# A change to a kernel

A Trainium2 kernel in raw Bass. Each change is traced through the code before it is run; then its result is given, and at the end why.

## The inputs

From the reference program:

~~~python
D_MODEL = 1024
BATCH = 1
SEQ = 512
DEPTH = 1
CHUNK = 64
Q_BLOCK = 128
EPS = 1e-6
DIFF_HEADS = 8
DIFF_DH = 64
DIFF_W = DIFF_HEADS * 2 * DIFF_DH
CH_HEADS = 8
CH_DH = 64
CH_W = CH_HEADS * CH_DH
CH_LEFT = 8
REL_CLIP = 128
PEER_HEADS = 8
PEER_NKEYS = 128
PEER_NEXP = PEER_NKEYS * PEER_NKEYS
PEER_DKEY = 128
PEER_TOPK = 16
PEER_BLOCK = 128
IN_SIZES = (DIFF_W, DIFF_W, DIFF_W, CH_W, CH_W, CH_W, D_MODEL, D_MODEL)
IN_COLS = sum(IN_SIZES)
IN_SPLITS = tuple(int(s) for s in np.cumsum(IN_SIZES)[:-1])
DEPTH_2 = 2
N_META = 16
N_MIXERS = 3
LEAD_PAD = (-N_META) % CHUNK
RMS_EPS = 1e-6
D_FF = 4 * D_MODEL
GDN_QK_HEADS = 8
GDN_V_HEADS = 16
GDN_HEAD_DIM = 128
GDN_CONV = 4
GDN_QK_DIM = GDN_QK_HEADS * GDN_HEAD_DIM
GDN_V_DIM = GDN_V_HEADS * GDN_HEAD_DIM
GDN_CONV_DIM = 2 * GDN_QK_DIM + GDN_V_DIM
GDN_IN = GDN_CONV_DIM + GDN_V_DIM + 2 * GDN_V_HEADS
MLSTM_HEADS = 8
MLSTM_QK_DIM = D_MODEL // 2
MLSTM_V_DIM = D_MODEL
MLSTM_DQK = MLSTM_QK_DIM // MLSTM_HEADS
def setup_inputs(seed=0):
    out = dict(first_inputs(seed))
    for name, value in second_inputs(seed + 1).items():
        if name != "x":
            out[name + "_2"] = value
    return out
def setup_inputs(seed=0):
    import zlib
    import numpy as np
    out = dict(_drawn_inputs(seed))
    spreads = {}
    factors = {'b_gate': 8.0,
     'diff_lk1': 2.774,
     'diff_lq2': 2.903,
     'diff_subln_w': 4.244,
     'chunk_rel_bias': 6.502,
     'norm2_w': 8.0,
     'peer_u': 2.943,
     'gdn_norm_2': 4.399,
     'mlstm_norm_2': 27.931,
     'ffn_norm_2': 3.299}
    for name, (base, spread) in spreads.items():
        noise = np.random.default_rng([zlib.crc32(name.encode()), seed]).standard_normal(out[name].shape)
        drawn = base * np.exp(spread * noise) if base else spread * noise
        out[name] = jnp.asarray(drawn.astype(out[name].dtype))
    for name, factor in factors.items():
        out[name] = (out[name] * factor).astype(out[name].dtype)
    return out
~~~

## The kernel

This version passes the check below. Parts that the changes do not touch are left out, as marked.

~~~python
from contextlib import ExitStack
import math
import numpy as np
import concourse.bass as bass
from concourse import mybir
ALU = mybir.AluOpType
ACT = mybir.ActivationFunctionType
F32 = mybir.dt.float32
F32R = mybir.dt.float32r
U32 = mybir.dt.uint32
AX = mybir.AxisListType.X
NEG = -1.0e30
# ... lines 13 to 22 left out
SHARED = dict(
    mdec="dec", mqk="kk", mvt="vtr", mkt="ktr", mo="so", msn="sn", if_mm="ba_mm", mdup_mm="dup_mm",
    mcum="cum", mdd="dd", mw="attn", mke="ke", mst="st", mog="og", mlp="lpd", mnum="r",
    mdup="dup", ml_exp="dec_exp", ml_in="gdn_in", mec="ec", mdd_exp="dd_exp", mbv="vd", mn="vn", mden="o",
# ... lines 27 to 32 stand in the diff
    def __init__(self, nc, ctx):
        self.nc, self.ctx = nc, ctx
# ... lines 35 to 40 left out
    def count(self, name, key, by, engine):
        sem = SHARED.get(name, name)
        assert self.giver.setdefault(sem, engine) == engine, (name, key, engine, self.giver[sem])
        assert (name, key) not in self.value, (name, key)
        self.total[sem] = self.total.get(sem, 0) + by
        self.value[name, key] = self.total[sem]
class Issued:
    def __init__(self, engine, ins, by):
        self.engine, self.ins, self.by = engine, ins, by
    def then_inc(self, name, *key):
        s = self.engine.signals
        if self.ins is None:
            s.count(name, key, self.by, self.engine.name)
        else:
            self.ins.then_inc(s.sem(name), self.by)
class Engine:
# ... lines 57 to 59 left out
    def wait_ge(self, name, *key):
        if self.q is None:
            return
        v = self.signals.value[name, key]
        sem = SHARED.get(name, name)
        if v > self.seen.get(sem, 0):
            self.q.wait_ge(self.signals.sem(sem), v)
            self.seen[sem] = v
    def mm(self, out, l, r, start=True, stop=True):
        return Issued(self, self.q and self.q.matmul(out, l, r, start=start, stop=stop), 1)
    def tr(self, out, in_, ident):
        return Issued(self, self.q and self.q.transpose(out, in_, ident), 1)
    def act(self, out, in_, func, bias=None, scale=1.0, accum=None):
        if self.q is None:
            return Issued(self, None, 1)
        kw = dict(scale=scale)
        if bias is not None:
            kw["bias"] = bias
        if accum is not None:
            kw["accum_out"] = accum
        if func in (ACT.Exp, ACT.Ln):
            if self.table != EXP_AND_LN:
                self.nc.add_instruction(mybir.InstLoadActFuncSet(
                    act_func_set_id=EXP_AND_LN, name=self.nc.get_next_instruction_name(),
                    engine=mybir.EngineType.Activation))
            self.table = EXP_AND_LN
        elif func in (ACT.Silu, ACT.Gelu, ACT.Sigmoid, ACT.Tanh):
            self.table = None
        return Issued(self, self.q.activation(out, in_, func, **kw), 1)
    def copy(self, out, in_):
        return self.act(out, in_, ACT.Copy)
    def tt(self, out, a, b, op):
        return Issued(self, self.q and self.q.tensor_tensor(out, a, b, op), 1)
# ... lines 93 to 98 left out
    def stt(self, out, a, s, b, op0, op1):
        return Issued(self, self.q and self.q.scalar_tensor_tensor(
            out=out, in0=a, scalar=s, in1=b, op0=op0, op1=op1), 1)
# ... lines 102 to 106 left out
        return Issued(self, self.q and self.q.tensor_reduce(out=out, in_=in_, op=op, axis=AX), 1)
# ... lines 108 to 111 left out
    def match_replace(self, out, vals, in_):
        return Issued(self, self.q and self.q.match_replace(
            out=out, in_to_replace=vals, in_values=in_, imm_value=-3.0e38), 1)
    def scan(self, out, a, b):
# ... lines 116 to 121 stand in the diff
        return Issued(self, self.q and self.q.scalar_tensor_tensor(
            out=out, in0=a, scalar=1.0, in1=b, op0=ALU.mult, op1=ALU.mult, accum_out=total), 1)
    def gather(self, out, rows, in_):
        return Issued(self, self.q and self.q.indirect_dma_start(
            out, None, in_, bass.IndirectOffsetOnAxis(ap=rows, axis=0)), 16)
    def dma(self, out, in_):
        return Issued(self, self.q and self.q.dma_start(out, in_), 16)
class Ring:
    def __init__(self, bufs, last=None, given=()):
        self.bufs, self.at, self.slot, self.before = bufs, {}, {}, {}
        self.free = [(j, tuple(given)) for j in range(len(bufs))]
        self.last = last
    def can(self, below=99):
        return any(j < below for j, _ in self.free)
    def take(self, key, below=99):
        assert self.can(below), ("no buffer has been given back", key)
        assert key not in self.at, key
        n = next(n for n, (j, _) in enumerate(self.free) if j < below)
        j, given = self.free.pop(n)
        self.at[key], self.slot[key], self.before[key] = self.bufs[j], j, given
        if self.last is not None:
            self.before[key] = self.last.get(self.bufs[j], ())
        return self.bufs[j]
    def give(self, key, *given):
        j = self.slot[key]
        self.free.append((j, given))
        if self.last is not None:
            self.last[self.bufs[j]] = given
def clear(engine, ring, key):
    for signal in ring.before[key]:
        engine.wait_ge(*signal)
    return ring.at[key]
def weave(main, side):
    for k in side:
        for _ in range(k):
            next(main, None)
    for _ in main:
# ... lines 159 to 162 left out
        live.sort(key=lambda s: (s[0] / s[3], s[1]))
# ... lines 164 to 231 left out
CONST_SMALL = ["ident", "mask", "lev0", "lev1", "lev2", "lev3", "lev4", "lev5", "iota"]
# ... lines 233 to 237 left out
        self.pieces = pieces
# ... lines 239 to 245 stand in the diff
        base_at = (nc.sbuf_base + 63) // 64 * 64
        NCOL = (nc.sbuf_usable_end - base_at) // 4 - 64
        ctx.enter_context(nc.sbuf_tensor("slab", [128, NCOL + 16], F32))
        PS = [ctx.enter_context(nc.psum_tensor(f"bank{i}", [128, 512], F32))[:, :] for i in range(8)]
        top = [0]
        n_alloc = [0]
        def alloc(name, *dims, dt=F32):
            n = int(np.prod(dims))
            o = top[0]
            top[0] += n
            assert top[0] <= NCOL, (name, top[0], NCOL)
            n_alloc[0] += 1
            a = nc.alloc_sbuf_tensor_at(f"{name}_{n_alloc[0]}", [128, n], dt, offset=base_at + 4 * o,
                                        align_bytes=4)[:, :]
            if len(dims) == 2:
                return a.rearrange("p (a b) -> p a b", a=dims[0])
            if len(dims) == 3:
                return a.rearrange("p (a b c) -> p a b c", a=dims[0], b=dims[1])
            return a
# ... lines 265 to 267 left out
        def do(kind, *args):
            ORDER.append((kind, args))
# ... lines 270 to 283 left out
        def send():
# ... lines 285 to 350 left out
        CST = alloc("cst", 9, 128)
        CS = {n: CST[:, i, :] for i, n in enumerate(CONST_SMALL)}
        CB_ = alloc("cols", 210)
        ROWP = alloc("rows", 8)
        IDENT = CS["ident"]
# ... lines 356 to 362 left out
        SQ = Ring([alloc("sq", 512) for _ in range(2)])
# ... lines 364 to 370 left out
        PA = banks(3, 4, 5, 6, 7)
# ... lines 372 to 374 left out
        def rms(key, ring, parts, n, scale, needs=()):
# ... lines 376 to 715 left out
        ROW_STEPS = []
# ... lines 717 to 720 left out
        def used(n):
            kind, k = ROW_STEPS[n]
            return ("dot", k) if kind == "u" else ("rsum", k)
        def rows(first, last):
# ... lines 725 to 729 left out
            for n in range(first, last):
# ... lines 731 to 733 left out
                kind, k = ROW_STEPS[n]
# ... lines 735 to 948 left out
        def three(ap, g):
            return ap[:, 3 * g:3 * g + 3, :]
        def b3(c128):
            return c128.unsqueeze(1).to_broadcast([128, 3, 128])
        def four(ap, g):
            return three(ap, g).rearrange("p c (h i) -> p c h i", h=2)
        def ps3(ps):
            return ps[:, 0:384].rearrange("p (c x) -> p c x", c=3)
# ... lines 957 to 961 left out
        RB = alloc("rb", 9, 64)[0:16]
        CUM = alloc("cum", 9, 64)[0:16]
        BC = alloc("bc", 9, 8)
        NBE = alloc("nbe", 9, 8)
# ... lines 966 to 973 stand in the diff
        XC = Ring([alloc("xc", 532) for _ in range(1)])
# ... lines 975 to 978 left out
        KD2 = alloc("xr", 9, 128)
        XR = Ring([three(KD2, g) for g in range(3)])
        RO = Ring([alloc("ro", 384) for _ in range(2)])
        BB, TA = alloc("bb", 9, 128), alloc("ta", 9, 128)
        work = top[0]
        RR = [alloc("rr", 9, 64)[0:16] for _ in range(3)]
        DUP = Ring([alloc("dup", 9, 2, 64)[0:16] for _ in range(2)])
        RST = alloc("rst", 576)[0:16]
        NA = alloc("na", 2)
        end = top[0]
# ... lines 989 to 994 stand in the diff
        def gates_gdn():
            do("gdn_load")
            do("gdn_zero")
            yield 1
            for n in range(2):
                for hf in range(2):
                    PA.take(("ba", n, hf))
                    PA.give(("ba", n, hf), ("ba", n, hf))
                    do("ba", n, hf)
                    yield 1
# ... lines 1005 to 1010 stand in the diff
                PA.take(("dup", n))
                do("gdn_dup", n)
                DUP.give(n, ("dup_mm", n))
# ... lines 1014 to 1019 stand in the diff
            def step():
# ... lines 1021 to 1107 left out
                    sums_part("ffn0", *x)
                OX.give(p, ("dense", g))
# ... lines 1110 to 1146 stand in the diff
                    PA.take(("x", p, lv, g))
                    XR.take((p, lv, g))
                    do("level_x", p, lv, g)
# ... lines 1150 to 1158 stand in the diff
                    XR.give((p, lv, g), ("tmm", p, lv, g))
                    yield 1
# ... lines 1161 to 1194 left out
        def scan_gdn(p):
            ST.take(p)
            for c in range(9):
# ... lines 1198 to 1214 left out
                PA.give(("so", p, c), ("o", p, c))
                if c < 8:
                    for d in range(2):
# ... lines 1218 to 1229 stand in the diff
            if 0 <= t - 3 < 8:
# ... lines 1231 to 1233 left out
        for t in range(11):
            streams = [(dense_gdn(t), 64 * (t < 8) + 32 * (2 <= t < 10) + 32 * (t > 2))]
# ... lines 1236 to 1242 stand in the diff
        ffn(0)
# ... lines 1244 to 1264 left out
        gates_done = (("mdup", 2, 1),)
# ... lines 1266 to 1440 left out
        for t in range(6):
            streams = [(dense_ml(t), 64 * (t < 4) + 32 * (1 <= t < 5) + 32 * (t > 1))]
# ... lines 1443 to 1450 left out
        def program(e, steps):
            for kind, args in ORDER:
                if kind in steps:
                    steps[kind](*args)
        def scratch_of(g):
            return scratch[g]
        def row_bcast(pe, row, h0, g, ps):
            v = ps[:, 0:384].rearrange("p (c h i) -> p c h i", c=3, h=2)
            nh = row.shape[0]
            for d in range(2):
                i = pe.mm(v[:, :, d, :], IDENT[0:nh, h0 + d:h0 + d + 1].to_broadcast([nh, 128]),
                          row[:, 3 * g:3 * g + 3, :])
            return i
        def cols_of(src, lv, o):
            b = 1 << lv
            return src.rearrange("p (m r) -> p m r", r=2 * b)[:, :, o:o + b]
        def pe_program(pe):
# ... lines 1468 to 1570 left out
            def onehot(tb, q8):
# ... lines 1572 to 1574 left out
                for q in range(2):
# ... lines 1576 to 1578 left out
                    i.then_inc("ohmm", tb, q8, q)
            def ba(n, hf):
# ... lines 1581 to 1590 left out
            def gdn_dup(n):
                ps = PS[clear(pe, PA, ("dup", n))]
                pe.wait_ge("dupx", n, 1)
                d = DUP.at[n].rearrange("p c d i -> p c (d i)")
# ... lines 1595 to 1619 stand in the diff
                    i = pe.tr(ps[:, n * 128:(n + 1) * 128], flat_pair(VD.at[p])[:, 3 * g + n, :], IDENT)
                i.then_inc("vtr", p, g)
            def keys_out(p, g):
                ps = PS[clear(pe, PA, ("ke", p, g))]
# ... lines 1624 to 1635 stand in the diff
                if lv == 1:
                    pe.wait_ge("ta0", p, g)
                else:
                    pe.wait_ge("ta", p, lv - 1, g)
                for n in range(3):
                    i = pe.mm(ps[:, n * 128:(n + 1) * 128], BB[:, 3 * g + n, :], TA[:, 3 * g + n, :])
                i.then_inc("xmm", p, lv, g)
# ... lines 1643 to 1662 stand in the diff
                for d in range(2):
                    i = pe.mm(ps[d * 64:d * 64 + 64, 0:128], KS.at[p][:, c, :], ST.at[p][:, d, :])
                i.then_inc("ksm", p, c)
            def scan_v(p, c):
# ... lines 1667 to 1669 left out
                else:
                    pe.wait_ge("bv", p, 0)
                pe.wait_ge("tb", p, 5, c // 3)
                pe.mm(ps[:, 0:128], TB.at[p][:, c, :],
                      RC.at[p, c] if c else flat_pair(VD.at[p])[:, 0, :]).then_inc("vnm", p, c)
            def scan_s(p, c):
# ... lines 1676 to 1678 left out
                pe.wait_ge("attn", p, c // 3)
                i = pe.mm(po[:, 0:128], vn, DD.at[p][:, c, :], True, c == 0)
                if c:
                    pe.wait_ge("qe", p, c // 3)
# ... lines 1683 to 1731 left out
            def ml_state(p, c):
# ... lines 1733 to 1737 left out
                pe.mm(ps[:, 128:256], KE1.at[p][:, c, :], ONES).then_inc("msn", p, c)
            def ml_scan(p, c):
# ... lines 1740 to 1746 left out
                bv, dd, ec = BV1.at[p][:, c, :], DD1.at[p][:, c, :], EC1.at[p][:, c, :]
                for x, o in ((bv, 0), (ONES, 128)):
                    i = pe.mm(ps[:, o:o + 128], x, dd, True, c == 0)
                    if c:
                        i = pe.mm(ps[:, o:o + 128], ST1.at[p, c][:, o:o + 128], ec, False, True)
                i.then_inc("mo", p, c)
            program(pe, dict(
# ... lines 1754 to 1760 stand in the diff
            def fence(i):
# ... lines 1762 to 1767 left out
            def split(n):
# ... lines 1769 to 1773 left out
                for k in range(0, 8, s.parts):
                    dv.wait_ge("w_hi", n, k)
                    dv.tt(lo[:, k:k + s.parts, :], raw[:, k:k + s.parts, :], hi[:, k:k + s.parts, :].bitcast(F32),
                          ALU.subtract).then_inc("w_lo_dv", n, k)
# ... lines 1778 to 2013 left out
            def gdn_exp():
                dv.wait_ge("dup", 0, 1)
                dv.wait_ge("dec_exp", 2)
                dv.stt(NBE, NBE, -1.0, BC, ALU.mult, ALU.mult).then_inc("nbe", 0)
            def conv(p, n):
# ... lines 2019 to 2022 left out
                dv.ts(yc, xc[:, 3:531], col("conv", 4 * blk + 3), None, ALU.mult).then_inc("conv", p, n, 3)
                for s in (2, 1, 0):
                    dv.wait_ge("conv", p, n, s + 1)
                    dv.stt(yc, xc[:, s:s + 528], col("conv", 4 * blk + s), yc, ALU.mult, ALU.add).then_inc(
                        "conv", p, n, s)
            def l2(p, n):
# ... lines 2029 to 2031 left out
                dv.wait_ge("rinv", "l2", p, n, 1)
                dv.wait_ge("gz", 16)
                dv.stt(dst[:, 0, 48:64], yc[:, 0:16], sc, r[:, 0:16], ALU.mult, ALU.mult).then_inc("qk", p, n, 0)
# ... lines 2035 to 2067 stand in the diff
            def level_x(p, lv, g):
                x = clear(dv, XR, (p, lv, g))
                dv.wait_ge("xmm", p, lv, g)
# ... lines 2071 to 2087 stand in the diff
                dv.wait_ge("bv", p, c // 3)
                dv.stt(rc, PS[PA.at["ks", p, c]][:, 0:128], NBE[:, c, p:p + 1], flat_pair(VD.at[p])[:, c, :],
                       ALU.mult, ALU.add).then_inc("r", p, c)
            def scan_s(p, c):
# ... lines 2092 to 2096 left out
                for d in range(2):
# ... lines 2098 to 2101 left out
                    else:
                        dv.stt(st[:, d, :], st[:, d, :], LB[:, c, 2 * p + d:2 * p + d + 1], ps,
                               ALU.mult, ALU.add).then_inc("st", p, c, d)
            def gdn_gate(p, g):
# ... lines 2106 to 2111 left out
            def gdn_split(p, e):
# ... lines 2113 to 2140 left out
            def ml_decay(p, g):
                dd = clear(dv, DD1, p)
# ... lines 2143 to 2147 left out
            def ml_pairs(p, g):
                dd, ke = DD1.at[p], clear(dv, KE1, p)
# ... lines 2150 to 2165 left out
            def ml_div(p, g):
# ... lines 2167 to 2170 left out
                dv.recip(three(den, g), three(den, g)).then_inc("mdv", p, g, 1)
                dv.wait_ge("mdv", p, g, 1)
                dv.tt(three(v2, g), three(v2, g), three(den, g), ALU.mult).then_inc("mnum", p, g)
# ... lines 2174 to 2180 left out
            def ml_split(p, e):
                oh, ol = OX1.at[p]
                dv.wait_ge("mogh", p, e)
                dv.tt(ol[:, e, :], ZM.at[p][:, e, 48:576], oh[:, e, :].bitcast(F32), ALU.subtract).then_inc(
                    "mogl", p, e)
            program(dv, dict(
                fence=fence, constants=constants, split=split, norm=norm, resid=resid, lam=lam, scores=scores,
                weigh=weigh, att_split=att_split, gated=gated, merge=merge, top16=top16, pairs=pairs, picked=picked,
# ... lines 2189 to 2196 stand in the diff
        def ac_program(ac):
# ... lines 2198 to 2201 left out
            def constants():
                ac.dma(CB_, X["cols"][:, :]).then_inc("const", 0)
                ac.dma(ROWP[0:16, 0:4], X["rows"][:, :]).then_inc("const", 1)
                ac.dma(CST, X["cst"].rearrange("p (a b) -> p a b", a=9)).then_inc("const", 2)
                ac.dma(H[:, :, 0:16], X["meta"].rearrange("p (k t) -> p k t", k=8)).then_inc("meta", 0)
                ac.wait_ge("ones", 1)
            def split(n):
# ... lines 2209 to 2211 left out
                ac.wait_ge(f"raw{RAWR.slot[n]}", n)
                for k in range(0, 8, s.parts):
                    ac.copy(hi[:, k:k + s.parts, :], raw[:, k:k + s.parts, :]).then_inc("w_hi", n, k)
# ... lines 2215 to 2248 left out
            def x_load():
# ... lines 2250 to 2380 left out
            def ba(n, hf):
# ... lines 2382 to 2401 left out
            def gdn_dup(n):
                ac.wait_ge("dup_mm", n)
                to_cols(PS[PA.at["dup", n]], 16, (BC, CC, LC, None)[n], LB if n == 3 else None, "dup", n)
            def gdn_exp():
# ... lines 2406 to 2409 left out
            def gdn_take(p, n, hf):
# ... lines 2411 to 2414 left out
                if n < 4:
                    xc = clear(ac, XC, (p, n))
                    ac.wait_ge("dense", g)
                    ac.copy(xc[:, 3 + a:3 + b], ps).then_inc("gdn_in", p, n, hf)
# ... lines 2419 to 2422 left out
            def conv_v(p, n):
                vb, yc = clear(ac, VD, p), YC.at[p, n]
                ac.wait_ge("conv", p, n, 0)
# ... lines 2426 to 2428 left out
            def conv_qk(p, n):
                yc = YC.at[p, n]
# ... lines 2431 to 2447 stand in the diff
                ac.copy(vn, PS[PA.at["vn", p, c]][:, 0:128]).then_inc("vn", p, c)
            def gdn_split(p, e):
                oh, _ = clear(ac, OX, p)
                ac.wait_ge("og", p, 2, 1)
                ac.copy(oh[:, e, :], ZG.at[p][:, e, 48:576]).then_inc("ogh", p, e)
            def scan_s(p, c):
                ac.wait_ge("so", p, c)
                ac.copy(flat_pair(VD.at[p])[:, c, :], PS[PA.at["so", p, c]][:, 0:128]).then_inc("o", p, c)
            def gw_load():
                ac.dma(GWT, X["w_if"].rearrange("p (k f) -> p k f", k=8)).then_inc("if_w", 0)
            def ml_load():
                ac.dma(RST1, X["reset"][0:8, :]).then_inc("mrst", 0)
            def gw_split():
                ac.wait_ge("if_w", 0)
                ac.copy(GWH, GWT).then_inc("gwh", 0)
# ... lines 2463 to 2500 left out
            def ml_decay(p, g):
                ec = clear(ac, EC1, p)
                ac.wait_ge("mdec", p, g)
                ac.act(three(ec, g), ps3(PS[PA.at["mdec", p, g]]), ACT.Exp).then_inc("mec", p, g)
            def ml_pairs(p, g):
                dd, bv = DD1.at[p], clear(ac, BV1, p)
                ac.wait_ge("mddm", p, g)
                ac.act(three(dd, g), three(dd, g), ACT.Exp).then_inc("mdd_exp", p, g)
                ac.wait_ge("mvt", p, g)
                ac.copy(three(bv, g), ps3(PS[PA.at["mvt", p, g]])).then_inc("mbv", p, g)
            def ml_scan(p, c):
# ... lines 2512 to 2514 left out
                ac.copy(flat_pair(VD1.at[p])[:, c, :], ps[:, 0:128]).then_inc("mn", p, c)
                ac.act(den[:, c, :], ps[:, 128:256], ACT.Abs).then_inc("mden", p, c)
            def ml_split(p, e):
                oh, _ = clear(ac, OX1, p)
                ac.wait_ge("mog", p, 2, 1)
                ac.copy(oh[:, e, :], ZM.at[p][:, e, 48:576]).then_inc("mogh", p, e)
            program(ac, dict(
                fence=fence, constants=constants, split=split, rms_sum=rms_sum, rms_squares=rms_squares, rms_part=rms_part, rms_inv=rms_inv, norm=norm, x_load=x_load, meta_in=meta_in, lam=lam, att_copy=att_copy,
                att_vt=att_vt, exps=exps, transp=transp, att_out=att_out, att_split=att_split, gate=gate,
# ... lines 2524 to 2531 stand in the diff
            def fence(i):
# ... lines 2533 to 2539 left out
            def split(n):
# ... lines 2541 to 2545 left out
                for k in range(0, 8, s.parts):
                    po.wait_ge("w_hi", n, k)
                    po.tt(lo[:, k:k + s.parts, :], raw[:, k:k + s.parts, :], hi[:, k:k + s.parts, :].bitcast(F32),
                          ALU.subtract).then_inc("w_lo_po", n, k)
# ... lines 2550 to 2556 left out
            def row(n):
                kind, k = ROW_STEPS[n]
# ... lines 2559 to 2567 left out
            def gdn_dup(n):
# ... lines 2569 to 2576 left out
                po.wait_ge("ba", 0, 1)
                if n:
                    po.wait_ge("cum", 0)
                for x in range(2):
                    po.tcopy(d[:, :, x, :], (RB, CUM, RR[0], RR[2])[n]).then_inc("dupx", n, x)
            def gdn_zero():
# ... lines 2583 to 2589 left out
            def keys_twice(p):
                if p:
                    po.wait_ge("tmm", p - 1, 5, 2)
                po.wait_ge("qk", p, 1, 1)
# ... lines 2594 to 2609 stand in the diff
                po.wait_ge("m", p, 0, g)
                po.tt(three(tb, g), b3(IDENT), three(tb, g), ALU.subtract).then_inc("tb0", p, g)
            def times_z(key):
# ... lines 2613 to 2644 left out
            def ml_decay(p, g):
                q2, dd, ec = flat_pair(QD1.at[p]), DD1.at[p], EC1.at[p]
                po.wait_ge("mdd", p, g, 0)
                po.tt(three(dd, g), three(dd, g), b3(CS["mask"]), ALU.add).then_inc("mddm", p, g)
                po.wait_ge("mec", p, g)
                po.wait_ge("ml_in", p, 0, 1, 1)
# ... lines 2651 to 2657 stand in the diff
                s = SLABS[n]
                buf = clear(sp, RAWR, n)
                sp.dma(buf, X[s.name][s.i]).then_inc(f"raw{RAWR.slot[n]}", n)
            def g_load(g):
                gj = clear(sp, GJ, g)
                for signal in g_done:
                    sp.wait_ge(*signal)
                sp.dma(gj.rearrange("p b j t -> p b (j t)"), scratch_of(g)).then_inc(f"gj{GJ.slot[g]}", g)
            def fetch(g):
                fs = clear(sp, FS, g)
# ... lines 2668 to 2673 stand in the diff
                sp.wait_ge("out", 0)
            def x_load():
                for n in (0, 2):
                    sp.dma(H[:, 2 * n:2 * n + 2, 16:528], X["x"].rearrange("p (k t) -> p k t", k=8)[
                        :, 2 * n:2 * n + 2, :]).then_inc(f"x_in{n}", 0)
# ... lines 2679 to 2685 stand in the diff
        block = ctx.enter_context(nc.Block())
        block.sync(lambda e: sp_program(Engine("sp", nc, signals, e)))
# ... lines 2688 to 2691 left out
def kernel(**inputs):
    import concourse.bacc as bacc
    from concourse.bass_utils import run_bass_kernel_spmd as run
    I = {k: np.asarray(v) for k, v in inputs.items()}
# ... lines 2696 to 2707 left out
    conv = I["gdn_conv_2"][0]
# ... lines 2709 to 2714 left out
    rows = np.zeros((16, 4), np.float32)
# ... lines 2716 to 2751 left out
    X = {n: nc.dram_tensor("in_" + n, a.shape, F32, kind="ExternalInput").ap() for n, a in arr.items()}
# ... lines 2753 to 2759 stand in the diff
~~~

## The check

Each version is built for the chip and then run in the instruction-level simulator with its race detector on. The run must end, and the outputs must be finite and agree with the reference within bounds. A version can fail by a data race, a semaphore race, a deadlock, NaN or inf, wrong values, a read of memory that it has not written, or a refusal by the build. The simulator fills memory that was never written with NaN and refuses most reads of bytes that still belong to an earlier tile.

## Change 1, to the kernel above

~~~diff
--- before.py
+++ after.py
@@ -27,6 +27,7 @@
     mz="gz", mrr="rr", mdupx="dupx", mddm="ddm", mqe="qe", mrz="rz", mrst="rst", if_w="ba_w", gwh="bah", gwl="bal")
 SHARED.update(oh="xh", mh="xh", ogh="xh", mogh="xh", ol="xl", ml="xl", ogl="xl", mogl="xl", gmax="gsum", gsub="gsum")
 SHARED["if"] = "ba"
+SHARED.update(rows0="gj0", rows1="gj1", beta0="fs0", beta1="fs1", rows_out="g_out0", ecum="ba")
 SHARED.update(dot="eq", rw="eq", rsum="eq", row_add="eq", list="eq", xt_mm="tk", row_tr="tk", xt="gexp", rgelu="gexp",
               x_in0="gj0", x_in2="gj1", lq="fs0", nd="fs1", x_in1="spill0", x_in3="spill1", ab="eq", abf="eq", cand="eq", if_f="eq", picked="eq", top_c="eq")
 class Signals:
@@ -116,6 +117,8 @@
         return Issued(self, self.q and self.q.tensor_tensor_scan(out, a, b, 0.0, ALU.mult, ALU.add), 1)
     def mset(self, out, v):
         return Issued(self, self.q and self.q.memset(out, v), 1)
+    def squares(self, out, in_):
+        return Issued(self, self.q and self.q.transpose(out, in_), 1)
     def drain(self):
         return Issued(self, self.q and self.q.drain(), 1)
     def dot(self, out, a, b, total):
@@ -239,7 +242,7 @@
 class Slab:
     def __init__(self, name, i):
         self.name, self.i = name, i
-def build(nc, X, out, scratch, scratch2):
+def build(nc, X, out, scratch, scratch2, scratch3):
     ctx = ExitStack()
     with ctx:
         signals = Signals(nc, ctx)
@@ -966,8 +969,9 @@
         CC = alloc("cc", 9, 8)
         LC = alloc("lc", 9, 8)
         LB = alloc("lb", 9, 16)
-        QS = Ring([alloc("q", 9, 64) for _ in range(2)])
-        KS = Ring([alloc("k", 9, 64) for _ in range(3)])
+        QK = alloc("qk", 5, 9, 64)
+        QS = Ring([QK[:, i, :, :] for i in (1, 3)])
+        KS = Ring([QK[:, i, :, :] for i in (0, 2, 4)])
         VD = Ring([alloc("vd", 9, 2, 64) for _ in range(3)])
         ZG = Ring([alloc("z", 2, 576)])
         OX = Ring([alloc2("og", 2, 528)])
@@ -989,6 +993,14 @@
         top[0] = work
         gates_done = (("dup", 3, 1), ("nbe", 0))
         QE, DD, TB, KE = (Ring([alloc(n, 9, 128) for _ in range(2)], given=gates_done) for n in ("qe", "dd", "tb", "ke"))
+        for pair in range(8):
+            QE.at[pair], DD.at[pair] = QE.bufs[pair % 2], DD.bufs[pair % 2]
+        def rows_in(p, g):
+            do("rows_in", p, g)
+        def beta_in(m):
+            if m < 24:
+                SQ.take(("beta", m // 3, m % 3))
+                do("beta_in", m // 3, m % 3)
         assert top[0] >= end
         PJ = {}
         out_ready = set()
@@ -1005,6 +1017,7 @@
             do("gdn_softplus")
             yield 2
             do("gdn_decay")
+            do("rows_out")
             yield 4
             for n in range(4):
                 DUP.take(n)
@@ -1014,6 +1027,11 @@
                 PA.give(("dup", n), ("dup", n, 1))
                 yield 2
             do("gdn_exp")
+            for p in range(2):
+                for g in range(3):
+                    rows_in(p, g)
+            beta_in(0)
+            beta_in(1)
             yield 1
         def dense_gdn(t):
             later = []
@@ -1110,37 +1128,26 @@
             for _, f in later:
                 f()
         def levels_gdn(p):
-            DD.take(p), TB.take(p), KE.take(p), QE.take(p)
+            TB.take(p), KE.take(p)
             do("keys_twice", p)
             for g in range(3):
-                PA.take(("dec", p, g))
                 do("decay", p, g)
-                PA.give(("dec", p, g), ("dd", p, g, 0))
+            yield 1
+            for g in range(3):
+                for n in ("kk", "vt"):
+                    PA.take((n, p, g))
+                do("pair", p, g)
+                PA.give(("kk", p, g), ("attn", p, g))
+                PA.give(("vt", p, g), ("bv", p, g))
+                SQ.give(("beta", p, g), ("bb", p, g, 1))
+                beta_in(3 * p + g + 2)
                 yield 1
-            for g in range(3):
-                for n in ("rb", "kk"):
-                    PA.take((n, p, g))
-                do("pair_kk", p, g)
-                PA.give(("kk", p, g), ("bb", p, g, 0))
-                PA.give(("rb", p, g), ("bb", p, g, 1))
-                yield 1
-            for g in range(3):
-                for n in ("kq", "vt"):
-                    PA.take((n, p, g))
-                do("pair_kq", p, g)
-                PA.give(("kq", p, g), ("attn", p, g))
-                PA.give(("vt", p, g), ("bv", p, g))
-                yield 1
-            QS.give(p, ("kq", p, 2), ("qe", p, 2))
+            QS.give(p, ("kk", p, 2), ("qe", p, 2))
             for g in range(3):
                 PA.take(("ke", p, g))
                 do("keys_out", p, g)
                 PA.give(("ke", p, g), ("ke", p, g))
-                yield 1
-            for g in range(3):
-                PA.take(("lev0", p, g))
                 do("level0", p, g)
-                PA.give(("lev0", p, g), ("ta0", p, g))
                 yield 1
             for lv in range(1, 6):
                 for g in range(3):
@@ -1150,9 +1157,6 @@
                     PA.give(("x", p, lv, g), ("x", p, lv, g))
                     yield 1
                 for g in range(3):
-                    if lv < 5:
-                        PA.take(("pd", p, lv, g))
-                        PA.give(("pd", p, lv, g), ("ta", p, lv, g))
                     PA.take(("pt", p, lv, g))
                     do("level_t", p, lv, g)
                     PA.give(("pt", p, lv, g), ("tb", p, lv, g))
@@ -1218,12 +1222,12 @@
                         PA.give(("sn", p, c, d), ("st", p, c, d))
                 VN.give((p, c), ("sn", p, c, 1) if c < 8 else ("so", p, 8))
                 yield 1
+                if c % 3 == 2 and p < 6:
+                    rows_in(p + 2, c // 3)
                 if c in (3, 6):
                     out_squares(p, c // 3 - 1)
             KS.give(p, ("ksm", p, 8))
             ST.give(p, ("so", p, 8))
-            QE.give(p, ("so", p, 8))
-            DD.give(p, ("so", p, 8))
             TB.give(p, ("vnm", p, 8))
             KE.give(p, ("sn", p, 7, 1))
         def scans(t):
@@ -1236,7 +1240,7 @@
             if t == 0:
                 streams.append((gates_gdn(), 20))
             if 0 <= t - 1 < 8:
-                streams.append((levels_gdn(t - 1), 45))
+                streams.append((levels_gdn(t - 1), 37))
             if t > 1:
                 streams.append((scans(t), 10 * (t > 2) + 26 * (t < 10)))
             merge(*streams)
@@ -1595,25 +1599,15 @@
                 for c in range(9):
                     i = pe.mm(ps[:, c * 16:(c + 1) * 16], d[:, c, :], IDENT[0:16, 0:16])
                 i.then_inc("dup_mm", n)
-            def decay(p, g):
-                ps = PS[clear(pe, PA, ("dec", p, g))]
-                pe.wait_ge("cum", 0)
-                row_bcast(pe, CUM, 2 * p, g, ps).then_inc("dec", p, g)
-            def pair_kk(p, g):
-                ps = PS[clear(pe, PA, ("rb", p, g))]
-                row_bcast(pe, RB, 2 * p, g, ps).then_inc("rb", p, g)
+            def pair(p, g):
                 ps = PS[clear(pe, PA, ("kk", p, g))]
                 pe.wait_ge("kd", p)
-                k = KS.at[p]
+                pe.wait_ge("qk", p, 0, 1)
+                first, second = sorted((2 * KS.slot[p], 2 * QS.slot[p] + 1))
                 for n in range(3):
-                    i = pe.mm(ps[:, n * 64:n * 64 + 64], KD2[:, 3 * g + n, :], k[:, 3 * g + n, :])
+                    i = pe.mm(ps[:, n * 128:(n + 1) * 128].rearrange("p (e i) -> p e i", e=2),
+                              KD2[:, 3 * g + n, :], QK[:, first:second + 1:second - first, 3 * g + n, :])
                 i.then_inc("kk", p, g)
-            def pair_kq(p, g):
-                ps = PS[clear(pe, PA, ("kq", p, g))]
-                pe.wait_ge("qk", p, 0, 1)
-                for n in range(3):
-                    i = pe.mm(ps[:, n * 64:n * 64 + 64], KD2[:, 3 * g + n, :], QS.at[p][:, 3 * g + n, :])
-                i.then_inc("kq", p, g)
                 ps = PS[clear(pe, PA, ("vt", p, g))]
                 pe.wait_ge("vd", p, 3, 1)
                 for n in range(3):
@@ -1624,12 +1618,6 @@
                 for n in range(3):
                     i = pe.mm(ps[:, n * 128:(n + 1) * 128], KD2[:, 3 * g + n, :], IDENT)
                 i.then_inc("ktr", p, g)
-            def level0(p, g):
-                ps = PS[clear(pe, PA, ("lev0", p, g))]
-                pe.wait_ge("tb0", p, g)
-                for n in range(3):
-                    i = pe.tr(ps[:, n * 128:(n + 1) * 128], TB.at[p][:, 3 * g + n, :], IDENT)
-                i.then_inc("lev0", p, g)
             def level_x(p, lv, g):
                 ps = PS[clear(pe, PA, ("x", p, lv, g))]
                 pe.wait_ge("bb", p, g, 1)
@@ -1643,20 +1631,16 @@
             def level_t(p, lv, g):
                 x = XR.at[p, lv, g]
                 b = 1 << lv
-                def part(key, lhs, rhs, o):
-                    ps = PS[clear(pe, PA, (key, p, lv, g))]
-                    pe.wait_ge("x", p, lv, g)
-                    if lv == 1:
-                        pe.wait_ge("tb0", p, g)
-                    else:
-                        pe.wait_ge("tb", p, lv - 1, g)
-                    for n in range(3):
-                        i = pe.mm(ps[:, n * 64:n * 64 + 64].rearrange("p (m r) -> p m r", r=b),
-                                  lhs(n), cols_of(rhs(n), lv, o))
-                    return i
-                if lv < 5:
-                    part("pd", lambda n: TB.at[p][:, 3 * g + n, :], lambda n: x[:, n, :], 0).then_inc("dmm", p, lv, g)
-                part("pt", lambda n: x[:, n, :], lambda n: TB.at[p][:, 3 * g + n, :], b).then_inc("tmm", p, lv, g)
+                ps = PS[clear(pe, PA, ("pt", p, lv, g))]
+                pe.wait_ge("x", p, lv, g)
+                if lv == 1:
+                    pe.wait_ge("tb0", p, g)
+                else:
+                    pe.wait_ge("tb", p, lv - 1, g)
+                for n in range(3):
+                    i = pe.mm(ps[:, n * 64:n * 64 + 64].rearrange("p (m r) -> p m r", r=b),
+                              x[:, n, :], cols_of(TB.at[p][:, 3 * g + n, :], lv, b))
+                i.then_inc("tmm", p, lv, g)
             def scan_r(p, c):
                 ps = PS[clear(pe, PA, ("ks", p, c))]
                 pe.wait_ge("st", p, c - 1, 1)
@@ -1754,7 +1738,7 @@
                 fence=fence, constants=constants, dense=dense, rms_sum=rms_sum, rms_total=rms_total, rms_part=rms_part, att_vt=att_vt, scores=scores, transp=transp,
                 values=values, key_scores=key_scores, weights=weights, x_rows=x_rows, row_sums=row_sums,
                 onehot=onehot, ba=ba,
-                gdn_dup=gdn_dup, decay=decay, pair_kk=pair_kk, pair_kq=pair_kq, keys_out=keys_out, level0=level0,
+                gdn_dup=gdn_dup, pair=pair, keys_out=keys_out,
                 level_x=level_x, level_t=level_t, scan_r=scan_r, scan_v=scan_v, scan_s=scan_s, ml_if=ml_if,
                 ml_dup=ml_dup, ml_decay=ml_decay, ml_pairs=ml_pairs, ml_state=ml_state, ml_scan=ml_scan))
         def dv_program(dv):
@@ -2035,33 +2019,33 @@
                 dv.stt(dst[:, 1:9, :], yc[:, 16:528].rearrange("p (c i) -> p c i", i=64), sc,
                        r[:, 16:528].rearrange("p (c i) -> p c i", i=64), ALU.mult, ALU.mult).then_inc("qk", p, n, 1)
             def decay(p, g):
-                dd = clear(dv, DD, p)
-                dv.wait_ge("nbe", 0)
-                dv.wait_ge("ec", p, g)
-                dv.tt(three(dd, g), ps3(PS[PA.at["dec", p, g]]),
-                      CC[:, 3 * g:3 * g + 3, p:p + 1].to_broadcast([128, 3, 128]), ALU.subtract).then_inc(
-                    "dd", p, g, 0)
-            def pair_kk(p, g):
-                pk = PS[PA.at["kk", p, g]][:, 0:192].rearrange("p (c i) -> p c i", c=3).unsqueeze(2).to_broadcast(
-                    [128, 3, 2, 64])
+                dd = DD.at[p]
+                dv.wait_ge("dup", 1, 1)
+                dv.wait_ge(f"rows{(3 * p + g) % 2}", p, g, 1)
+                for c in range(3 * g, 3 * g + 3):
+                    dv.stt(dd[:, c, :], dd[:, c, :], CC[:, c, p:p + 1], CS["mask"], ALU.subtract, ALU.add).then_inc(
+                        "dd", p, c)
+            def pair(p, g):
+                k_first = KS.slot[p] <= QS.slot[p]
+                kk, kq = (PS[PA.at["kk", p, g]][:, 0:384].rearrange("p (c e i) -> p c e i", c=3, e=2)[
+                    :, :, e, :].unsqueeze(2).to_broadcast([128, 3, 2, 64]) for e in ((0, 1) if k_first else (1, 0)))
                 if p:
                     dv.wait_ge("xmm", p - 1, 5, 2)
                 dv.wait_ge("kk", p, g)
                 dv.wait_ge("dd_exp", p, g)
-                dv.tt(four(BB, g), pk, four(DD.at[p], g), ALU.mult).then_inc("bb", p, g, 0)
-                dv.wait_ge("rb", p, g)
+                dv.tt(four(BB, g), kk, four(DD.at[p], g), ALU.mult).then_inc("bb", p, g, 0)
+                dv.wait_ge(f"beta{SQ.slot['beta', p, g]}", p, g)
                 dv.wait_ge("bb", p, g, 0)
-                dv.tt(three(BB, g), ps3(PS[PA.at["rb", p, g]]), three(BB, g), ALU.mult).then_inc("bb", p, g, 1)
-            def pair_kq(p, g):
-                pk = PS[PA.at["kq", p, g]][:, 0:192].rearrange("p (c i) -> p c i", c=3).unsqueeze(2).to_broadcast(
-                    [128, 3, 2, 64])
-                dv.wait_ge("kq", p, g)
-                dv.tt(four(DD.at[p], g), pk, four(DD.at[p], g), ALU.mult).then_inc("attn", p, g)
+                beta = SQ.at["beta", p, g][:, 0:384].rearrange("p (c x) -> p c x", c=3)
+                dv.tt(three(BB, g), beta, three(BB, g), ALU.mult).then_inc("bb", p, g, 1)
+                dv.tt(four(DD.at[p], g), kq, four(DD.at[p], g), ALU.mult).then_inc("attn", p, g)
                 dv.wait_ge("vtr", p, g)
+                dv.wait_ge("dup", 0, 1)
                 dv.tt(three(flat_pair(VD.at[p]), g), ps3(PS[PA.at["vt", p, g]]),
                       BC[:, 3 * g:3 * g + 3, p:p + 1].to_broadcast([128, 3, 128]), ALU.mult).then_inc("bv", p, g)
             def keys_out(p, g):
                 ke = clear(dv, KE, p)
+                dv.wait_ge("dec_exp", 0)
                 dv.wait_ge("ktr", p, g)
                 dv.tt(three(ke, g), ps3(PS[PA.at["ke", p, g]]),
                       LC[:, 3 * g:3 * g + 3, p:p + 1].to_broadcast([128, 3, 128]), ALU.mult).then_inc("ke", p, g)
@@ -2071,17 +2055,18 @@
                 dv.tt(x, ps3(PS[PA.at["x", p, lv, g]]), b3(CS[f"lev{lv}"]), ALU.mult).then_inc("x", p, lv, g)
             def level_t(p, lv, g):
                 b = 1 << lv
-                def less(key, what, t, o):
-                    pd = PS[PA.at[key, p, lv, g]][:, 0:192].rearrange("p (m r) -> p m r", r=b)
-                    to = cols_of(three(t, g).rearrange("p c x -> p (c x)"), lv, o)
-                    return dv.tt(to, to, pd, ALU.subtract)
-                if lv == 1:
-                    dv.wait_ge("ta0", p, g)
+                pt = PS[PA.at["pt", p, lv, g]][:, 0:192].rearrange("p (m r) -> p m r", r=b)
+                tb = three(TB.at[p], g).rearrange("p c x -> p (c x)")
+                to = cols_of(tb, lv, b)
+                dv.wait_ge("tmm", p, lv, g)
+                dv.tt(to, to, pt, ALU.subtract).then_inc("tb", p, lv, g)
                 if lv < 5:
-                    dv.wait_ge("dmm", p, lv, g)
-                    less("pd", "dmm", TA, 0).then_inc("ta", p, lv, g)
-                dv.wait_ge("tmm", p, lv, g)
-                less("pt", "tmm", TB.at[p], b).then_inc("tb", p, lv, g)
+                    dv.wait_ge("tb", p, lv, g)
+                    dv.squares(three(TA, g).rearrange("p c x -> p (c x)"), tb).then_inc("ta", p, lv, g)
+            def level0(p, g):
+                dv.wait_ge("tb0", p, g)
+                dv.squares(three(TA, g).rearrange("p c x -> p (c x)"),
+                           three(TB.at[p], g).rearrange("p c x -> p (c x)")).then_inc("ta0", p, g)
             def scan_r(p, c):
                 rc = clear(dv, RC, (p, c))
                 dv.wait_ge("ksm", p, c)
@@ -2189,8 +2174,8 @@
                 pick=pick, weights=weights, low=low, listed=listed, row_dot=row_dot, row_weight=row_weight,
                 row_sum=row_sum, row_sums=row_sums, onehot=onehot, gelu=gelu, weighted=weighted,
                 relu2=relu2, ba_split=ba_split, gdn_softplus=gdn_softplus, gdn_decay=gdn_decay,
-                gdn_exp=gdn_exp, conv=conv, l2=l2, decay=decay, pair_kk=pair_kk, pair_kq=pair_kq, keys_out=keys_out,
-                level_x=level_x, level_t=level_t, scan_r=scan_r, scan_s=scan_s, gdn_gate=gdn_gate,
+                gdn_exp=gdn_exp, conv=conv, l2=l2, decay=decay, pair=pair, keys_out=keys_out,
+                level0=level0, level_x=level_x, level_t=level_t, scan_r=scan_r, scan_s=scan_s, gdn_gate=gdn_gate,
                 gdn_split=gdn_split, gw_split=gw_split, gw_bias=gw_bias, ml_if=ml_if, ml_softplus=ml_softplus, ml_logf=ml_logf,
                 ml_decay=ml_decay, ml_pairs=ml_pairs, ml_state=ml_state, ml_div=ml_div, ml_gate=ml_gate,
                 ml_split=ml_split))
@@ -2431,17 +2416,14 @@
                 ac.wait_ge("conv", p, n, 0)
                 ac.act(yc, yc, ACT.Silu).then_inc("silu", p, n)
             def decay(p, g):
-                if p:
-                    ac.wait_ge("xmm", p - 1, 5, 2)
-                ac.wait_ge("dec", p, g)
-                ac.act(three(TA, g), ps3(PS[PA.at["dec", p, g]]), ACT.Exp).then_inc("ec", p, g)
-            def pair_kk(p, g):
-                ac.wait_ge("ddm", p, g)
+                ac.wait_ge("dd", p, 3 * g + 2)
                 ac.act(three(DD.at[p], g), three(DD.at[p], g), ACT.Exp).then_inc("dd_exp", p, g)
-            def level0(p, g):
-                ac.wait_ge("lev0", p, g)
-                ac.wait_ge("qe", p, g)
-                ac.copy(three(TA, g), ps3(PS[PA.at["lev0", p, g]])).then_inc("ta0", p, g)
+            def rows_out():
+                ac.wait_ge("cum", 0)
+                ac.act(RR[1], CUM, ACT.Exp).then_inc("ecum", 0)
+                ac.wait_ge("ecum", 0)
+                for i, x in enumerate((CUM, RR[1], RB)):
+                    ac.dma(scratch3[i].rearrange("c h i -> h c i"), x).then_inc("rows_out", i)
             def scan_v(p, c):
                 vn = clear(ac, VN, (p, c))
                 ac.wait_ge("vnm", p, c)
@@ -2524,8 +2506,8 @@
                 merge=merge, keys=keys, query=query, spill=spill, key_scores=key_scores, weights=weights, listed=listed, x_rows=x_rows, row_gelu=row_gelu, g_out=g_out,
                 onehot=onehot, gelu=gelu, weighted=weighted, relu2=relu2,
                 gdn_load=gdn_load, ba_load=ba_load, gw_load=gw_load, ba_split=ba_split, ba=ba, gdn_softplus=gdn_softplus, gdn_dup=gdn_dup,
-                gdn_exp=gdn_exp, gdn_take=gdn_take, conv_v=conv_v, conv_qk=conv_qk, decay=decay, pair_kk=pair_kk,
-                level0=level0, scan_v=scan_v, scan_s=scan_s, gdn_split=gdn_split,
+                gdn_exp=gdn_exp, gdn_take=gdn_take, conv_v=conv_v, conv_qk=conv_qk, decay=decay, rows_out=rows_out,
+                scan_v=scan_v, scan_s=scan_s, gdn_split=gdn_split,
                 ml_load=ml_load, gw_split=gw_split, ml_if=ml_if, ml_softplus=ml_softplus, ml_dup=ml_dup, ml_exp=ml_exp,
                 ml_take=ml_take, ml_decay=ml_decay, ml_pairs=ml_pairs, ml_scan=ml_scan, ml_split=ml_split))
         def po_program(po):
@@ -2594,16 +2576,12 @@
                 po.tcopy(KD2.rearrange("p c (d i) -> p c d i", d=2),
                          KS.at[p].unsqueeze(2).to_broadcast([128, 9, 2, 64])).then_inc("kd", p)
             def decay(p, g):
-                dd = DD.at[p]
-                po.wait_ge("dd", p, g, 0)
-                po.tt(three(dd, g), three(dd, g), b3(CS["mask"]), ALU.add).then_inc("ddm", p, g)
-            def pair_kq(p, g):
-                qe = clear(po, QE, p)
+                qe = QE.at[p]
                 q = QS.at[p][:, 3 * g:3 * g + 3, :].unsqueeze(2).to_broadcast([128, 3, 2, 64])
                 po.wait_ge("qk", p, 0, 1)
-                po.wait_ge("ec", p, g)
-                po.tt(four(qe, g), q, four(TA, g), ALU.mult).then_inc("qe", p, g)
-            def keys_out(p, g):
+                po.wait_ge(f"rows{(3 * p + g) % 2}", p, g, 1)
+                po.tt(four(qe, g), q, four(qe, g), ALU.mult).then_inc("qe", p, g)
+            def pair(p, g):
                 tb = clear(po, TB, p)
                 po.wait_ge("bb", p, g, 1)
                 po.tt(three(tb, g), three(BB, g), b3(CS["lev0"]), ALU.mult).then_inc("m", p, 0, g)
@@ -2651,7 +2629,7 @@
                 po.tt(three(ec, g), three(ec, g), three(q2, g), ALU.mult).then_inc("mqe", p, g)
             program(po, dict(
                 fence=fence, constants=constants, split=split, att_bias=att_bias, row=row,
-                gdn_dup=gdn_dup, gdn_zero=gdn_zero, keys_twice=keys_twice, decay=decay, pair_kq=pair_kq, keys_out=keys_out, times_z=times_z,
+                gdn_dup=gdn_dup, gdn_zero=gdn_zero, keys_twice=keys_twice, decay=decay, pair=pair, times_z=times_z,
                 ml_dup=ml_dup, ml_zero=ml_zero, ml_decay=ml_decay))
         def sp_program(sp):
             def send(n):
@@ -2668,6 +2646,25 @@
                 for n in range(4):
                     sp.wait_ge(f"spill{n}", 4 * g + n)
                 sp.dma(fs, scratch2[4 * g:4 * g + 4].rearrange("j p t -> p j t")).then_inc(f"fs{FS.slot[g]}", g)
+            def rows_in(p, g):
+                m = 3 * p + g
+                name = f"rows{m % 2}"
+                if p < 2:
+                    for signal in gates_done:
+                        sp.wait_ge(*signal)
+                    sp.wait_ge("rows_out", 2)
+                else:
+                    sp.wait_ge("so", p - 2, 3 * g + 2)
+                if m > 1:
+                    sp.wait_ge(name, (m - 2) // 3, (m - 2) % 3, 1)
+                for i, x in enumerate((DD.at[p], QE.at[p])):
+                    sp.dma(three(x, g), scratch3[i, 3 * g:3 * g + 3, 2 * p:2 * p + 2, :].rearrange(
+                        "c h i -> c (h i)").partition_broadcast(128)).then_inc(name, p, g, i)
+            def beta_in(p, g):
+                b = clear(sp, SQ, ("beta", p, g))[:, 0:384]
+                sp.wait_ge("rows_out", 2)
+                sp.dma(b.rearrange("p (c x) -> p c x", c=3), scratch3[2, 3 * g:3 * g + 3, 2 * p:2 * p + 2, :].rearrange(
+                    "c h i -> c (h i)").partition_broadcast(128)).then_inc(f"beta{SQ.slot['beta', p, g]}", p, g)
             def store():
                 sp.wait_ge("resid", len(GROUPS) - 1)
                 sp.dma(out.rearrange("p (k t) -> p k t", k=8), H[:, :, 16:528]).then_inc("out", 0)
@@ -2679,7 +2676,7 @@
             def lam_load():
                 sp.dma(LQ, X["lq"].rearrange("p (k t) -> p k t", k=4)).then_inc("lq", 0)
                 sp.dma(ND, X["negdist"][:, :]).then_inc("nd", 0)
-            program(sp, dict(x_load=x_load, lam_load=lam_load, send=send, g_load=g_load, fetch=fetch, store=store))
+            program(sp, dict(x_load=x_load, lam_load=lam_load, send=send, g_load=g_load, fetch=fetch, rows_in=rows_in, beta_in=beta_in, store=store))
         programs = dict(sp=sp_program, pe=pe_program, dv=dv_program, ac=ac_program, po=po_program)
         for name, write in programs.items():
             write(Engine(name, nc, signals))
@@ -2753,7 +2750,8 @@
     out = nc.dram_tensor("out_0", (128, 4096), F32, kind="ExternalOutput").ap()
     scratch = nc.dram_tensor("scratch", (32, 128, NT // 32, 128), F32, kind="Internal").ap()
     scratch2 = nc.dram_tensor("scratch2", (4 * AHEAD, 128, NT), F32, kind="Internal").ap()
-    build(nc, X, out, scratch, scratch2)
+    scratch3 = nc.dram_tensor("scratch3", (3, 9, 16, 64), F32, kind="Internal").ap()
+    build(nc, X, out, scratch, scratch2, scratch3)
     r = run(nc, [{"in_" + n: a for n, a in arr.items()}], core_ids=[0])
     got = r.results[0]["out_0"]
     return c(got.reshape(128, 8, 512).transpose(2, 1, 0)).reshape(1, 512, 1024)
~~~

### Trace

1. Hunks in order.
- SHARED: rows0/1 → gj0/1, beta0/1 → fs0/1, rows_out → g_out0, ecum → ba.
- Engine gains `squares` (vector transpose); `build` gains scratch3.
- QS and KS become slots 1,3 and 0,2,4 of one QK of 5x9x64.
- QE.at and DD.at are fixed by parity; helpers `rows_in` and `beta_in` appear.
- gates_gdn adds rows_out, six rows_in and beta 0,1.
- levels_gdn drops the dec, rb, kq, lev0 and pd banks and merges into `pair`.
- scan_gdn adds rows_in(p+2) and drops the QE/DD gives; weight 45 → 37.
- PE: one matmul per chunk over (K,Q); level0 and pd removed.
- DV: decay by stt, `pair`, level0 and level_t through `squares`.
- AC: exp of DD moves to decay; rows_out added. PO: QE scaled in place; `pair` builds TB.
- SP: broadcast loads from scratch3, shape (3,9,16,64).

2. QK. `alloc("qk", 5, 9, 64)` is 2880 words, the old 2+3 buffers of 576. K slot s is index 2s, Q slot s is 2s+1. p=0: K 0, Q 1, slice 0:2:1. p=1: K 2, Q 3, slice 2:4:1. p=2 with K slot 2, Q slot 0: sorted (1,4), slice 1:5:3, giving 1 and 4. Two entries each time. `KS.slot <= QS.slot` is 2k < 2q+1, so the DV picks the right half. Three outputs of 128 columns are 384 fp32, within one 512-column bank.

3. PE reads of K and Q: K is covered through `kd` (Pool waited `qk p 1 1`), Q by `qk p 0 1`. QS goes back on `("kk", p, 2)` and `("qe", p, 2)`, both readers. KS goes back on ksm 8, later on the same in-order PE. Bank kk is given on `attn`, the second DV read; the first precedes it by `bb 0`. Closed.

4. Broadcast content. rows_out stores [16,9,64] as "h c i"; rows_in reads chunks 3g..3g+2, heads 2p..2p+1, merged "(h i)" with stride 64, into [128,3,128]. Element (d,i) of chunk c is CUM[2p+d,c,i], what row_bcast produced. DV decay computes (row − CC) + mask, the old value; CC is covered by `dup 1 1`. Exp(CUM) rows replace Exp of the broadcast. Beta rows use RB. Same values.

5. Who writes the rows_out sources? CUM: `cum 0`. RR[1]: ecum, awaited before the DMA. RB: Pool's existing wait for RB is `ba 0 1`. Does `cum 0` cover it for the DMA? The scan consumes the decay projection, which follows beta's take in gates order; the softplus and decay bodies are left out. Whether DV still reads RR[1] after cum is also in left-out lines; the visible dup sources are RB, CUM, RR[0] and RR[2], so RR[1] does not feed a later copy.

6. Overlay: from `work`, RR takes words 0..1727, DUP 1728..4031, RST to 4607. QE is 0..2303, DD 2304..4607. RR[1] at 576..1151 lies in QE.bufs[0], only. rows_in for p<2 waits both gates_done signals and `rows_out 2`, so the store's read has ended before QE is overwritten. TB starts at 4608 and touches only NA, under gates_done. Closed.

7. Reuse for p≥2: SP waits `("so", p-2, 3g+2)`. For c=2 that matmul reads DD after attn and QE after `qe`; c=0 skips QE but c=1,2 take the wait. PE matmuls complete in order, so the group's three chunks are finished. p=7, g=2 waits so(5,8). Closed.

8. Semaphore counting. A DMA gives 16 in pieces, and two in flight sharing one semaphore make intermediate values meaningless, as the Trainium skill states on DMA completion. Here rows{m%2} gets 32 per group and waits name only i=1, the total; m+2 is not issued before m's total is seen. rows_out is awaited only at its third, 48 above its start. beta is one DMA per slot, and the refill waits `bb p g 1`, whose producer saw the prior beta. All closed. Givers: gj and fs already belong to sp, and g_out0 and ba go with AC steps; a mismatch would assert, but nothing printed shows one.

9. Deadlock by the in-order SP queue? rows_in(p+2) follows scan p's chunk in ORDER; beta_in(m+2) follows pair m. levels(p) runs at t=p+1; the `t > 1` scan with lag two runs p-2 at t=p, so its loads precede decay(p). Every wait points backwards in ORDER. No cycle.

10. SQ slots: beta 0 and 1 take both buffers, and each give is followed by a take until m=23. Any other SQ.take in that period would hit the "no buffer has been given back" assertion. The bodies of rms, out_squares and sums_part are left out; printed lines show no other taker. This stays open, unproved. Width 384 fits 512.

11. `squares` on [128,384]: the vector transpose works on independent 32x32 blocks, as the Trainium skill says of the DVE path. Is a full transpose needed? TB after lev0 has 2x2 diagonal blocks; after level lv, 2^(lv+1). lv=4 gives 32x32, on 32-aligned positions (chunk starts are multiples of 128). TA is last used at lv=5, which needs ta 4. lv=5 makes 64-blocks, but `if lv < 5` skips the transpose. Off-diagonal blocks are exact zeros: x is masked by lev, and pt of zeros is zero. So the block transpose equals the full one. Both dims are multiples of 32, SBUF to SBUF.

12. TA and TB hazards: squares waits `tb0` or `tb p lv g`, so its same-engine read is fenced. PE's reads of TA at lv end at xmm, awaited by DV level_x before level_t. Across pairs, DV pair waits `xmm p-1 5 2` ahead of BB and TA. The TB write waits tmm. PE level_x waits `ta`. Closed.

13. Removed waits. DV decay's `nbe 0` is gone, while scan_r reads NBE: rows(0,g) was issued only after SP waited nbe, and DV waits rows, so it is covered. BC gained `dup 0 1`; LC gained `dec_exp 0`, and DV had already waited `dec_exp 2` in gdn_exp. KD2 overwritten by x: xmm(p,1,g) follows all the ktr matmuls on PE. Next keys_twice waits tmm p-1 5 2.

14. DD chain: AC exp waits `dd p 3g+2`, the total after three stt. DV pair waits dd_exp, then BB, then attn in place, after BB's read. Pool `pair` clears TB, waits `bb p g 1`, then tb0. Operands: at most one PSUM input per DV instruction, three free dims on kk. Yields: 1+3+3+30 = 37, matching the weight.

15. Weighing: no fault is found. The riskiest new accesses are the in-flight reloads of DD and QE, closed by `sp.wait_ge("so", p - 2, 3 * g + 2)`, and the block transpose, closed by `if lv < 5`. Residual risk sits in unseen takers of SQ (a build assertion) and unseen readers of RR[1]. The forecast is a pass.

Verdict before the run: it passes the check (chance of passing: 77 in 100).

### Result

The version deadlocked.

~~~text
DeadlockException: Deadlock detected!
simulate(): machine quiescent with 62 timeline(s) still parked — deadlock:
  core 0 I-1200: parked on SemWait { wait: SyncWait { sync_type: semaphore, id: 119, ant_name: Some("s_dup"), wait_mode: sem_ge_imm, wait_value: Some(13), wait_reg: None }, receive_overhead_ns: 0 }
  core 0 I-12726: parked on SemWait { wait: SyncWait { sync_type: semaphore, id: 171, ant_name: Some("s_attn"), wait_mode: sem_ge_imm, wait_value: Some(1), wait_reg: None }, receive_overhead_ns: 29 }
~~~

## Trying a fix

Two of the 62 parked timelines are printed. I-1200 waits for `s_dup` at 13; `mdup` shares that semaphore, and 13 is likely the count of `("mdup", 2, 1)`. I-12726 waits for `s_attn` at 1, the first `attn`.
The change's `for signal in gates_done:` sits in `sp_program`, which runs only after `build` has rebound `gates_done` to `(("mdup", 2, 1),)`. So the first `rows_in` waits for an mLSTM signal. Its loads feed `decay`, then `dd_exp`, `pair` and `attn`; the mLSTM stage follows all of those.
The repair must make this loop wait for the GDN pair, `("dup", 3, 1)` and `("nbe", 0)`. Rings took their tuple at construction, so only this late reading needs mending. No other printed line reads `gates_done` late.

~~~diff
--- before.py
+++ after.py
@@ -2651,5 +2651,5 @@
                 name = f"rows{m % 2}"
                 if p < 2:
-                    for signal in gates_done:
+                    for signal in (("dup", 3, 1), ("nbe", 0)):
                         sp.wait_ge(*signal)
                     sp.wait_ge("rows_out", 2)
~~~

Both named signals come from steps that stand before `rows_in` in ORDER, so SP can pass and DD and QE get loaded, while the reuse of the RR and DUP words stays guarded. No signal is added and no count or space changes. The deadlock stopped the run before any `attn`, so a fault in the block transpose, the broadcast loads or the shared semaphores could still show. A pass is likelier than not. Chance of passing: 77 in 100.

The patched version passed the check.

The run confirms that waiting for `("dup", 3, 1)` and `("nbe", 0)` ends the deadlock; the patched version was not run on a chip. The patch cures the fault and gives up no part of the change and no intended overlap, and the printed code shows no other place to mend. The first cause's reading of 13 as the `mdup` count rests on `to_cols`, whose lines are left out, as its "likely" admits. The place of `ml_dup` in ORDER is in left-out lines too; the patched run, which differs only in this wait, bears out that it stands later. The pass covers the whole program, not each hunk alone.

## Why change 1 failed

The deciding rule is that a Python closure reads an enclosing variable when it is called, and the code's own order shows it. In the printed lines, the name was used before the change only as `given=gates_done`, evaluated at once, and these GDN rings stored `tuple(given)` ahead of the rebinding. A chip would hang as well: the wait is emitted into the program, and the Trainium skill's page on debugging hangs lists an unsatisfiable set of semaphore waits as a cause.

The trace in hindsight. Step 6 went wrong: "rows_in for p<2 waits both gates_done signals". It took the value from the hunk that defines the rings, without asking when `rows_in` executes.

Step 9's "Every wait points backwards in ORDER" is false for this wait, since `mdup` belongs to the later `ml_dup` work, and so its "No cycle" is false too. Step 13 rests on the same error: in the failing version the loop did not name `nbe 0`, so SP had not waited for it as the step claims. The patched version names it, and the cover for the wait removed from DV `decay` then holds.

To carry over. When a change makes a deferred engine function read a variable of the enclosing builder, search the whole builder for later assignments to that name and resolve each wait with the value it has when the function is called.
